# A change to a kernel

A Trainium2 kernel in raw Bass for eight cores. Each change is traced through the code before it is run; then its result is given, and at the end why.

## The inputs

From the reference program:

~~~python
D_MODEL = 1024
BATCH = 16
SEQ = 2048
DEPTH = 2
N_META = 16
HEAD_DIM = 64
N_Q_HEADS = D_MODEL // HEAD_DIM
N_KV_HEADS = N_Q_HEADS // 4
GQA_GROUP = N_Q_HEADS // N_KV_HEADS
WINDOW = 128
BLOCK = 128
POOL_WINDOWS = (2, 4, 8, 16)
N_POOL_GROUPS = len(POOL_WINDOWS)
POOL_GROUP_DIM = D_MODEL // N_POOL_GROUPS
D_FF = ((8 * D_MODEL // 3 + 255) // 256) * 256
N_MIXERS = 2
N_ATTN_LAYERS = (DEPTH + 1) // N_MIXERS
N_POOL_LAYERS = DEPTH // N_MIXERS
QKV_DIM = (N_Q_HEADS + 2 * N_KV_HEADS) * HEAD_DIM
RMS_EPS = 1e-6
NEG_INF = -1e30
kernel_name = 'hybrid_window_gqa_multiscale_pool_macaron'
def setup_inputs(seed: int = 0) -> dict:
    key = jax.random.key(seed)
    ks = jax.random.split(key, 16)
    nrm = jax.random.normal
    f32 = jnp.float32
    return {
        'x': nrm(ks[0], (BATCH, SEQ, D_MODEL), f32),
        'meta_tokens': nrm(ks[1], (N_META, D_MODEL), f32),
        'ffn_norm': 1.0 + 0.02 * nrm(ks[2], (DEPTH, 2, D_MODEL), f32),
        'w_gate_up': nrm(ks[3], (DEPTH, 2, D_MODEL, 2 * D_FF), f32) * D_MODEL ** -0.5,
        'w_down': nrm(ks[4], (DEPTH, 2, D_FF, D_MODEL), f32) * D_FF ** -0.5,
        'mixer_norm': 1.0 + 0.02 * nrm(ks[5], (DEPTH, D_MODEL), f32),
        'w_qkv': nrm(ks[6], (N_ATTN_LAYERS, D_MODEL, QKV_DIM), f32) * D_MODEL ** -0.5,
        'q_norm': 1.0 + 0.02 * nrm(ks[7], (N_ATTN_LAYERS, HEAD_DIM), f32),
        'k_norm': 1.0 + 0.02 * nrm(ks[8], (N_ATTN_LAYERS, HEAD_DIM), f32),
        'sink_logit': nrm(ks[9], (N_ATTN_LAYERS, N_Q_HEADS), f32),
        'w_o': nrm(ks[10], (N_ATTN_LAYERS, N_Q_HEADS * HEAD_DIM, D_MODEL), f32) * (N_Q_HEADS * HEAD_DIM) ** -0.5,
        'w_pool_in': nrm(ks[11], (N_POOL_LAYERS, D_MODEL, D_MODEL), f32) * D_MODEL ** -0.5,
        'w_pool_group': nrm(ks[12], (N_POOL_LAYERS, N_POOL_GROUPS, POOL_GROUP_DIM, POOL_GROUP_DIM), f32) * POOL_GROUP_DIM ** -0.5,
        'pool_scale': 1.0 + 0.02 * nrm(ks[13], (N_POOL_LAYERS, D_MODEL), f32),
        'w_pool_out': nrm(ks[14], (N_POOL_LAYERS, D_MODEL, D_MODEL), f32) * D_MODEL ** -0.5,
    }
~~~

## The kernel

This version passes the check below. Parts that the changes do not touch are left out, as marked.

~~~python
import numpy as np
from contextlib import ExitStack
import concourse.bass as bass
import concourse.mybir as mybir
from concourse.bass_utils import run_bass_kernel_spmd
F32 = mybir.dt.float32
BF16 = mybir.dt.bfloat16
AF = mybir.ActivationFunctionType
ALU = mybir.AluOpType
AX = mybir.AxisListType
D = 1024
SEQ = 2048
NM = 16
L = SEQ + NM
KC = 8
NJ = 22
EPS = 1e-6
# ... lines 18 to 21 left out
    def __init__(self, name, lo=None, hi=None, grp=None, excl=False):
# ... lines 23 to 28 left out
        self.lo = lo
        self.hi = hi
        self.ov = []
class Op:
    __slots__ = ("idx", "eng", "thr", "fn", "dur", "deps", "sem", "inc", "nbytes", "val", "end", "done", "tag")
    def __init__(self, idx, eng, thr, fn, dur, deps, sem, inc, nbytes):
        self.idx = idx
        self.eng = eng
        self.thr = thr
        self.fn = fn
        self.dur = dur
        self.deps = deps
        self.sem = sem
        self.inc = inc
        self.nbytes = nbytes
# ... lines 44 to 52 stand in the diff
        self.tag = ""
        self.bufs = []
        self.semkeys = []
    def buf(self, name, lo=None, size=None, grp=None, excl=False):
        b = Buf(name, lo, None if lo is None else lo + size, grp, excl)
        if lo is not None:
            for o in self.bufs:
                if o.lo < b.hi and b.lo < o.hi and (grp is None or o.grp != grp):
                    o.ov.append(b)
                    b.ov.append(o)
            self.bufs.append(b)
        return b
    def _add(self, eng, thr, fn, dur, reads, writes, sem, inc, nbytes, also):
# ... lines 66 to 83 left out
        op = Op(idx, eng, thr, fn, dur, deps, sem, inc, nbytes)
# ... lines 85 to 95 left out
    def op(self, eng, thr, fn, dur, reads=(), writes=(), also=False):
        return self._add(eng, thr, fn, dur, reads, writes, eng, 1, 0, also)
    def dma(self, eng, thr, semkey, items, nbytes, reads=(), writes=()):
        if semkey not in self.semkeys:
            self.semkeys.append(semkey)
        dur = (0.6 if eng == "pool" else 0.06) * len(items)
        return self._add(eng, thr, items, dur, reads, writes, semkey, 16 * len(items), nbytes, False)
# ... lines 103 to 167 left out
    def emit(self, order, block, semobj, last):
        ops = self.ops
        def run(e, h):
            known = {}
            for o in order[e]:
# ... lines 173 to 183 left out
                if o.nbytes:
                    for dst, src in o.fn:
                        h.dma_start(out=dst, in_=src).then_inc(semobj[o.sem], 16)
# ... lines 187 to 194 left out
        def _(h):
            run("pe", h)
        @block.scalar
        def _(h):
            run("act", h)
        @block.vector
        def _(h):
            run("dve", h)
        @block.gpsimd
        def _(h):
# ... lines 205 to 207 left out
def t_dve(n):
    return 0.16 + n / 960.0
def t_act(n):
    return 0.2 + n / 1200.0
KS = 4
JS = [(0, 4), (4, 8), (8, 12), (12, 17), (17, 22)]
U0 = [(0, 400), (400, 384), (784, 256)]
U1 = [(1040, 512), (1552, 512)]
# ... lines 216 to 224 stand in the diff
        return nc.dram_tensor(name, list(shape), F32, kind="ExternalInput").ap()
    xT = din("xT", [2, 128, KC, L])
    wgu = din("wgu", [4, 128, NJ, 2048])
    wd = din("wd", [4, 128, KC, NJ * 128])
    cst_d = din("cst", [128, 208])
# ... lines 230 to 234 left out
    wq_d = din("wq", [128, KC, D])
# ... lines 236 to 244 left out
    R = Rec()
    with ExitStack() as st:
        ent = st.enter_context
        TOT = 220928
        sb = ent(nc.sbuf_tensor("sb", [128, TOT // 4], F32))
        ps = ent(nc.psum_tensor("ps", [128, 8, 512], F32))
        def carve(off, nbytes, dt=F32):
            a = sb[:, off // 4:(off + nbytes) // 4]
            return a.bitcast(BF16) if dt == BF16 else a
        class Area:
            def __init__(self, base):
                self.at = base
            def take(self, nbytes, dt=F32):
                off = self.at
                self.at += (nbytes + 31) // 32 * 32
                assert self.at <= TOT, (self.at, TOT)
                return off, carve(off, nbytes, dt)
        ar = Area(0)
        _, CST = ar.take(832)
        _, IDF = ar.take(512)
        _, IDB = ar.take(256, BF16)
        _, ONE = ar.take(256, BF16)
        gains = CST[:, 0:48].rearrange("p (g k) -> p g k", k=KC)
# ... lines 268 to 273 left out
        nhalf = CST[:, 139:140]
        invc = CST[:, 140:204].rearrange("p (g e) -> p g e", e=16)
        Bc = R.buf("cst")
        BPS = [R.buf("ps%d" % i, excl=True) for i in range(8)]
        XNo, XN = ar.take(KC * 1040 * 2, BF16)
        ACo, AC = ar.take(NJ * 1040 * 2, BF16)
        NW = 5
# ... lines 281 to 297 stand in the diff
        rot = {}
        def nxt(key, n):
            v = rot.get(key, 0)
            rot[key] = (v + 1) % n
            return v
        HB = {}
        def h_new(stage, s, t0, t1):
            e = (t0, t1, [R.buf("h") for _ in range(KC)])
            HB.setdefault((stage, s), []).append(e)
            return e[2]
        def h_bufs(stage, s, t0, t1, m=None):
            if stage < 0:
                return []
            out = []
            got = 0
            for a, b, bufs in HB[(stage, s)]:
                if a < t1 and t0 < b:
                    got += min(b, t1) - max(a, t0)
                    out += bufs if m is None else [bufs[m]]
            assert got == t1 - t0, (stage, s, t0, t1, got)
            return out
        def h_ap(stage, s, t0, t1):
# ... lines 320 to 339 stand in the diff
            blk = [(min(i * m, n - m), m) for i in range(nb)]
            i = nxt("rr", 2)
            ra, bra = RA[i]
            rb, brb = RB[i]
            def mm(h):
                for j, (a, w) in enumerate(blk):
                    for k in range(kc):
                        ins = h.matmul(ps[:w, bk, 508 + j:509 + j], lhsT=Sv[:, k, a:a + w], rhs=ONE[:, 0:1], start=(k == 0), stop=(k == kc - 1))
                return ins
            R.op("pe", thr, mm, 0.09 * nb * kc, reads=[bsq, Bc], writes=[BPS[bk]])
            R.op("dve", thr, lambda h: h.tensor_scalar(out=ra[:m, 0:nb], in0=ps[:m, bk, 508:508 + nb], scalar1=1.0 / D, scalar2=EPS, op0=ALU.mult, op1=ALU.add),
                 0.2, reads=[BPS[bk]], writes=[bra])
            R.op("pool", thr, lambda h: h.tensor_tensor(out=rb[:m, 0:nb], in0=ra[:m, 0:nb], in1=nhalf[:m, :].to_broadcast([m, nb]), op=ALU.pow),
                 0.6 + 0.15 * nb, reads=[bra, Bc], writes=[brb])
            def mt(h):
                for j, (a, w) in enumerate(blk):
# ... lines 356 to 361 stand in the diff
            nt = sum(n for _, n in tiles)
            subs = subtiles(tiles)
            XV = XN[:, 0:KC * nt].rearrange("p (k t) -> p k t", k=KC)
            AV = AC[:, 0:NJ * nt].rearrange("p (j t) -> p j t", j=NJ)
            kx = ("x", nt)
            if kx not in XNB:
                XNB[kx] = [R.buf("xn", XNo, KC * 1040 * 2, "xn%d" % nt) for _ in subs]
                ACB[kx] = [[R.buf("ac", ACo + 2 * (j * nt + a - t0), 2 * n, "ac%d" % nt) for a, n in tiles] for j in range(NJ)]
# ... lines 370 to 391 stand in the diff
                w = nxt("w", NW)
                Wv = Wt[w][1][:, 0:2048].rearrange("p (g k c) -> p g k c", g=2, k=KC)
                R.dma("pool", "W", "w%d" % w, [(Wt[w][1][:, 0:2048], wgu[f, :, j, :])], 128 * 2048 * 4, reads=[H1[1][1]] if first and j == 1 else [H1[4][1]] if first and j == 2 else [], writes=[BW[w]])
                for ti, (a, n) in enumerate(tiles):
                    pg = nxt("gu", 2)
                    for g in range(2):
                        for k0 in range(0, KC, KS):
                            def mm(h, g=g, pg=pg, a=a, n=n, Wv=Wv, k0=k0):
                                for k in range(k0, k0 + KS):
                                    ins = h.matmul(ps[:, 2 * pg + g, :n], lhsT=Wv[:, g, k, :], rhs=XV[:, k, a - t0:a - t0 + n], start=(k == 0), stop=(k == KC - 1))
                                return ins
                            R.op("pe", "F", mm, t_pe(*[n] * KS), reads=[BW[w]] + xbufs(a, n), writes=[BPS[2 * pg + g]])
                    t = nxt("t", NT)
                    T = Tt[t][1]
                    R.op("act", "F", lambda h, pg=pg, n=n, T=T: h.activation(out=T[:, :n], in_=ps[:, 2 * pg, :n], func=AF.Tanh, scale=0.5),
                         t_act(n), reads=[BPS[2 * pg]], writes=[BT[t]])
                    R.op("dve", "F", lambda h, pg=pg, n=n, T=T: h.scalar_tensor_tensor(out=T[:, :n], in0=T[:, :n], scalar=1.0, in1=ps[:, 2 * pg, :n], op0=ALU.add, op1=ALU.mult),
                         t_dve(n), reads=[BT[t], BPS[2 * pg]], writes=[BT[t]])
                    R.op("dve", "F", lambda h, pg=pg, n=n, T=T, j=j, a=a: h.tensor_tensor(out=AV[:, j, a - t0:a - t0 + n], in0=T[:, :n], in1=ps[:, 2 * pg + 1, :n], op=ALU.mult),
                         t_dve(n), reads=[BT[t], BPS[2 * pg + 1]], writes=[ACB[kx][j][ti]])
            hb = h_new(dst, s, t0, t0 + nt)
            for m in range(KC):
# ... lines 414 to 420 stand in the diff
                    bk = nxt("dn", 3)
                    for j0, j1 in JS:
                        def mm(h, j0=j0, j1=j1, bk=bk, a=a, n=n, Wv=Wv):
                            for j in range(j0, j1):
                                ins = h.matmul(ps[:, bk, :n], lhsT=Wv[:, j, :], rhs=AV[:, j, a - t0:a - t0 + n], start=(j == 0), stop=(j == NJ - 1))
                            return ins
                        R.op("pe", "F", mm, t_pe(*[n] * (j1 - j0)), reads=[BW[w]] + [ACB[kx][j][ti] for j in range(j0, j1)], writes=[BPS[bk]])
                    R.op("dve", "F", lambda h, bk=bk, a=a, n=n, Rv=Rv: h.scalar_tensor_tensor(
# ... lines 429 to 437 stand in the diff
            return a, R.buf(name, off, nbytes)
        Ko, Kt = am.take(2 * L * 2, BF16)
        Kt = Kt.rearrange("p (r t) -> p r t", r=2)
        Vo, Vt = am.take(17 * 512, BF16)
        Vt = Vt.rearrange("p (b r x d) -> p b r x d", b=17, r=2, x=2)
# ... lines 443 to 445 left out
        QKV0 = am.at
        BK = [R.buf("K%d" % b, Ko, 4 * L, "K") for b in range(17)]
        BV = [R.buf("V%d" % b, Vo, 17 * 512, "V") for b in range(17)]
        aq = Area(QKV0)
        WQ, BWQ = mtake(aq, "wq", 16384, BF16)
        WQ = WQ.rearrange("p (k c) -> p k c", k=KC)
        WKV, BWKV = mtake(aq, "wkv", 8192, BF16)
# ... lines 453 to 460 stand in the diff
        KN = [mtake(aq, "kn%d" % i, 1024) for i in range(2)]
        QS = [mtake(aq, "qs%d" % i, 2048, BF16) for i in range(2)]
        CX = [mtake(aq, "cx%d" % i, 128) for i in range(2)]
        CY = [mtake(aq, "cy%d" % i, 128) for i in range(2)]
        at = Area(QKV0)
        WO, BWO = mtake(at, "wo", 16384, BF16)
        WO = WO.rearrange("p (k c) -> p k c", k=KC)
        NABS, Btab = mtake(at, "nabs", 1536)
        NABS = NABS.rearrange("p (r a) -> p r a", r=3)
        BM0, Bbm0 = mtake(at, "bm0", 512)
        BMM, Bbmm = mtake(at, "bmm", 64)
        NB0, Bnb0 = mtake(at, "nb0", 64)
        QT = [mtake(at, "qt%d" % i, 2048, BF16) for i in range(2)]
        TM = [mtake(at, "tm%d" % i, 6144) for i in range(2)]
        TMM, BTMM = mtake(at, "tmm", 2048)
        PT = [mtake(at, "pt%d" % i, 3072, BF16) for i in range(4)]
        PM = [mtake(at, "pm%d" % i, 1024, BF16) for i in range(2)]
# ... lines 478 to 489 stand in the diff
                R.op("dve", "M", lambda h: h.memset(Vm, 0.0), 0.3, writes=[BVm])
            blocks = [(0, 16)] + [(16 + 128 * i, 128) for i in range(16)]
            def qkv(b):
                ks, nk = blocks[b]
                i = b % 2
                hq, bhq = HQ[i]
                Hb = hq[:, 0:KC * nk].rearrange("p (k t) -> p k t", k=KC)
# ... lines 497 to 518 stand in the diff
                            ins = h.matmul(ps[:nk, bk, :], lhsT=xv[:, k, :], rhs=W_[:, k, c0:c0 + 512], start=(k == 0), stop=(k == KC - 1))
                        return ins
                    R.op("pe", "M", mm, t_pe(*[512] * 8), reads=[bxq, bw], writes=[BPS[bk]])
                    R.op("act", "M", lambda h, bk=bk, r0=r0: h.activation(out=raw[:nk, r0:r0 + 512], in_=ps[:nk, bk, :], func=AF.Copy),
                         t_act(512), reads=[BPS[bk]], writes=[braw], also=bk < 6)
                yield
# ... lines 525 to 534 stand in the diff
                kn, bkn = KN[i]
                qn, bqn = QN[i]
# ... lines 537 to 544 stand in the diff
                qs, bqs = QS[i]
                qv = qs[:, 0:8 * nk]
                def mk(h):
                    for r in range(2):
                        ins = h.transpose(ps[:, 6, 128 * r:128 * r + nk], kn[:nk, 128 * r:128 * r + 128], IDF[:nk, :nk])
                    return ins
                R.op("pe", "M", mk, 0.6, reads=[bkn, Bc], writes=[BPS[6]])
                tb = ps[:, 7, :].bitcast(BF16)
                def mq(h):
                    for c in range(8):
                        ins = h.transpose(tb[:, 128 * c:128 * c + nk], qn[:nk, 128 * c:128 * c + 128], IDB[:nk, :nk])
# ... lines 556 to 563 left out
                if b == 0:
                    for r in range(2):
                        for x in range(2):
                            lo = 64 * x
# ... lines 568 to 629 left out
                    def mm(h, bks=bks, kks=kks, nk=nk):
                        for x in range(2):
                            ins = h.matmul(ps[:nk, bks[x], :W], lhsT=Kt[64 * x:64 * x + 64, p, kks:kks + nk], rhs=qv[64 * x:64 * x + 64, p * W:p * W + W], start=True, stop=True)
                        return ins
# ... lines 634 to 662 left out
                    def mm(h, r=r, kb=kb, last=last):
                        for bk in (6, 7):
                            for x in range(2):
                                kv = 2 * p + x
                                if r == 0:
                                    w = (Vm if bk == 6 else ONE[:, 0:64])[32 * kv:32 * kv + 32, :]
                                    ins = h.matmul(ps[64 * x:64 * x + 64, bk, :W], lhsT=w, rhs=pm[32 * kv:32 * kv + 32, :W], start=True, stop=False,
                                                   tile_position=(32 * kv, 64 * x))
                                else:
                                    nk = blocks[kb][1]
                                    w = Vt[:nk, kb, p, x, :] if bk == 6 else ONE[:nk, 0:64]
                                    pt = PT[o["pt"][x]][0]
                                    ins = h.matmul(ps[64 * x:64 * x + 64, bk, :W], lhsT=w, rhs=pt[:nk, (r - 1) * 512:(r - 1) * 512 + W], start=False, stop=last,
                                                   tile_position=(0, 64 * x))
                        return ins
                    R.op("pe", "M", mm, t_pe(W, W) + 0.2, reads=[BVm, bpm, Bc] if r == 0 else [BV[kb], Bc] + [PT[i][1] for i in o["pt"]], writes=[BPS[6], BPS[7]])
                    o["next"] = r + 1
            def pv_out(o):
                W = 4 * o["nq"]
                ri = nxt("rd", 2)
                rd, brd = RD[ri]
# ... lines 684 to 691 left out
            def fin(o, ri):
                b, nq, p = o["b"], o["nq"], o["p"]
                W = 4 * nq
                rd, brd = RD[ri]
                g0 = 0 if b == 0 else (b - 1) // 2 * 256 + 16
                ng = 16 if b == 0 else 256
                ov = OT[:, 0:8 * ng].rearrange("p (c t) -> p c t", c=8)
                a0 = blocks[b][0] - g0
                od, bod = OD[ri]
                first_o = p == 0 and (b == 0 or b % 2 == 1)
                R.op("dve", "M", lambda h: h.tensor_tensor(
                    out=ov[:, 4 * p:4 * p + 4, a0:a0 + nq], in0=od[:, :W].rearrange("p (g a) -> p g a", g=4), in1=rd[:, :W].rearrange("p (g a) -> p g a", g=4), op=ALU.mult),
                    t_dve(W), reads=[bod, brd], writes=[BOT], also=not first_o)
                if p == 1 and b % 2 == 0:
                    oproj(g0, ng, ov)
# ... lines 707 to 713 stand in the diff
                    def mm(h, m=m, bk=bk):
                        for c in range(8):
                            ins = h.matmul(ps[:, bk, :ng], lhsT=WO[:, c, 128 * m:128 * m + 128], rhs=ov[:, c, :], start=(c == 0), stop=(c == 7))
                        return ins
# ... lines 718 to 724 stand in the diff
            for qb, p in work:
                cur = scores(qb, p, prev)
                if fins is not None:
                    fin(*fins)
                fins = None
# ... lines 730 to 737 left out
        ap_ = Area(MIX)
        WI, BWI = mtake(ap_, "wi", 16384, BF16)
        WI = WI.rearrange("p (k c) -> p k c", k=KC)
        WP, BWP = mtake(ap_, "wp", 16384, BF16)
        WP = WP.rearrange("p (k c) -> p k c", k=KC)
# ... lines 743 to 755 stand in the diff
        WT, BWT = mtake(aw, "wt", 16384, BF16)
        WT = WT.rearrange("p (k c) -> p k c", k=KC)
        WG, BWG = mtake(aw, "wg", 4096, BF16)
        WG = WG.rearrange("p (k c) -> p k c", k=KC)
        SC, BSC = mtake(aw, "sc", 4096)
        def poolmix(s):
            src, dst = 3, 4
# ... lines 763 to 767 left out
            for m in range(KC):
                for gg in range(2):
                    bk = 4 + nxt("p", 4)
                    def mm(h, m=m, gg=gg, bk=bk):
                        for g2 in range(2):
                            g = 2 * gg + g2
                            for kk in range(2):
                                ins = h.matmul(ps[:, bk, 256 * g2:256 * g2 + 256], lhsT=WT[:, 2 * g + kk, 128 * m:128 * m + 128], rhs=WG[:, 2 * g + kk, :],
                                               start=(kk == 0), stop=(kk == 1))
                        return ins
# ... lines 778 to 802 stand in the diff
                    hw = 1 << g
                    ui = ch % 2
                    U, bu = UU[ui]
                    bk = 4 + nxt("p", 4)
                    def mm(h, ch=ch, bk=bk, n=n, Xv=Xv):
                        for k in range(KC):
                            ins = h.matmul(ps[:, bk, :n], lhsT=WI[:, k, 128 * ch:128 * ch + 128], rhs=Xv[:, k, :], start=(k == 0), stop=(k == KC - 1))
                        return ins
# ... lines 811 to 818 left out
                    cur, bcur = U, bu
# ... lines 820 to 822 left out
                    while w_ <= hw:
                        T, bt = TT[lv % 2]
                        ln -= w_
                        R.op("dve", "M", lambda h, cur=cur, T=T, w_=w_, ln=ln: h.tensor_tensor(out=T[:, 0:ln], in0=cur[:, 0:ln], in1=cur[:, w_:w_ + ln], op=ALU.add),
                             t_dve(ln), reads=[bcur], writes=[bt])
                        cur, bcur = T, bt
                        w_ *= 2
# ... lines 830 to 836 stand in the diff
                        R.op("dve", "M", lambda h, U=U, ch=ch, hw=hw, Pv=Pv: h.tensor_tensor(out=Pv[:, ch, 0:hw], in0=PS_[:, 0:hw], in1=U[:, 8:8 + hw], op=ALU.subtract),
                             0.15, reads=[BPSM, bu], writes=[BPL[ch]])
                    if o1 == L and hw > 1:
                        nr = hw - 1
                        tb = no - nr
                        R.op("dve", "M", lambda h, cur=cur, g=g, hw=hw, nr=nr, tb=tb: h.tensor_tensor(out=PS_[:, 0:nr], in0=cur[:, 8 + tb - hw:8 + tb - hw + nr], in1=invc[:, g, 8:8 + nr], op=ALU.mult),
                             0.15, reads=[bcur, Bc], writes=[BPSM])
# ... lines 844 to 846 left out
                for m in range(KC):
                    ri = nxt("pr", 6)
                    rv, brv = PR[ri]
                    R.dma("sp", "ML", "pr%d" % ri, [(rv[:, 0:no], h_ap(src, s, o0, o1)[:, m, :])], 128 * no * 4, reads=h_bufs(src, s, o0, o1, m), writes=[brv])
                    bk = 4 + nxt("p", 4)
                    def mm(h, m=m, bk=bk, no=no, Pv=Pv):
                        for c in range(8):
                            ins = h.matmul(ps[:, bk, :no], lhsT=WP[:, c, 128 * m:128 * m + 128], rhs=Pv[:, c, :], start=(c == 0), stop=(c == 7))
                        return ins
# ... lines 856 to 862 stand in the diff
            for tiles in ((U0L if f == 3 else U0), U1):
                ffn_unit(s, f, tiles, src, dst)
        ffn(0, 0)
        ffn(1, 0)
        attention(0, True)
# ... lines 868 to 880 left out
        sems = {k: ent(nc.semaphore("s_" + k)) for k in ["pe", "act", "dve", "pool", "sp"]}
# ... lines 882 to 967 left out
    for core in range(8):
# ... lines 969 to 977 left out
    res = run_bass_kernel_spmd(nc, in_maps, core_ids=list(range(8)))
    out = np.empty((16, SEQ, D), f)
    for core in range(8):
# ... lines 981 to 983 left out
~~~

## The check

Each version is built for the chip and then run in the instruction-level simulator with its race detector on. The run must end, and the outputs must be finite and agree with the reference within bounds. A version can fail by a data race, a semaphore race, a deadlock, NaN or inf, wrong values, a read of memory that it has not written, or a refusal by the build. The simulator fills memory that was never written with NaN and refuses most reads of bytes that still belong to an earlier tile. The race detector takes semaphore waits and drains, with what follows from them, as order. Queue order serves between TensorE's matmuls and transposes, except in the row-tile case below; on another engine it does not order a compute instruction's write after an earlier compute instruction's read, whatever the distance. It also counts as data races, when nothing orders them, two engines on one PSUM bank and 32-partition quadrant, reads included; two matmuls from different row tiles of one tiling mode into one bank and quadrant; and two Pool instructions in which different Q7 cores both read or both write the same 16 partitions, the cores being counted from each operand's start partition. A wait on an engine's compute instruction covers its earlier compute instructions. Most reads of SBUF or PSUM bytes last written under another tensor's name are refused, padding included.

## Change 1, to the kernel above

~~~diff
--- before.py
+++ after.py
@@ -44,9 +44,9 @@
         self.val = None
         self.end = None
         self.done = False
-PRIO = {"C": 0, "MW": 1, "MQ": 1, "ML": 1, "MS": 2, "M": 3, "N": 4, "NL": 5, "R": 6, "S": 7, "W": 8, "F": 9}
+PRIO = {"C": 0, "Q": 5, "MW": 1, "MQ": 1, "MT": 4, "ML": 1, "MS": 2, "M": 3, "N": 4, "NL": 5, "R": 6, "S": 7, "W": 8, "F": 9}
 SEMLAT = 0.15
-LEAD = {("dve", "F"): 0.3, ("act", "F"): 0.3}
+LEAD = {}
 class Rec:
     def __init__(self):
         self.ops = []
@@ -216,9 +216,11 @@
 U0L = [(16, 512), (528, 512)]
 def subtiles(tiles):
     t0 = tiles[0][0]
-    n = sum(x for _, x in tiles)
-    s = 208 if n == 1040 else 256
-    return [(t0 + i, s) for i in range(0, n, s)]
+    if t0 == 0:
+        return [(0, 144), (144, 256), (400, 256), (656, 256), (912, 128)]
+    return [(t0 + i, 256) for i in range(0, 1024, 256)]
+def blocks_of(t0, t1):
+    return [(b, a, n) for b, a, n in [(0, 0, 16)] + [(i + 1, 16 + 128 * i, 128) for i in range(16)] if t0 <= a < t1]
 def build_program(ffns=4):
     nc = bass.Bass("TRN2", target_bir_lowering=False, dynamic_dma_scratch_size=8192)
     def din(name, shape):
@@ -281,17 +283,26 @@
         Wt = [ar.take(5632, BF16) for _ in range(NW)]
         NR = 3
         Rt = [ar.take(4160) for _ in range(NR)]
-        HNs = [(ar.take(8192)[1], R.buf("hn")) for _ in range(2)]
+        HN = (ar.take(8192)[1], R.buf("hn"))
         NT = 2
         Tt = [ar.take(2048) for _ in range(NT)]
-        SQo, SQ = ar.take(4096, BF16)
-        _, SA = ar.take(2048)
+        SQo, SQ = ar.take(4160, BF16)
+        FA = (ar.take(4160)[1], R.buf("fa"))
+        FS = [(ar.take(2080, BF16)[1], R.buf("fs")) for _ in range(2)]
+        MC, RC, BRC = {}, {}, {}
+        for k in range(5):
+            for s_ in range(2):
+                x = ar.take(136)[1]
+                MC[(k, s_)], RC[(k, s_)] = x[:, 0:17], x[:, 17:34]
+                BRC[(k, s_)] = [R.buf("rc") for _ in range(17)]
         RA = [(ar.take(32)[1], R.buf("ra")) for _ in range(2)]
         RB = [(ar.take(32)[1], R.buf("rb")) for _ in range(2)]
         BW = [R.buf("w%d" % i) for i in range(NW)]
         BR = [R.buf("r%d" % i) for i in range(NR)]
+        Rt.append((SQo, carve(SQo, 4160)))
+        BR.append(R.buf("r3", SQo, 4160))
         BT = [R.buf("t%d" % i) for i in range(NT)]
-        BSQ, BSA = R.buf("sq"), R.buf("sa")
+        BSQ = R.buf("sq", SQo, 4160)
         XNB = {}
         ACB = {}
         MIX = ar.at
@@ -320,20 +331,61 @@
             return xT[s, :, :, t0:t1] if stage < 0 else hd[stage][s][:, :, t0:t1]
         H1 = [(carve(MIX + 12288 * i, 8192), R.buf("h1_%d" % i, MIX + 12288 * i, 8192)) for i in range(5)]
         S1 = [(carve(MIX + 12288 * i + 8192, 4096, BF16), R.buf("s1_%d" % i, MIX + 12288 * i + 8192, 4096)) for i in range(5)]
-        H1[0] = HNs[1]
+        H1[0] = HN
         for i in range(5):
-            Hv = H1[i][0][:, 0:KC * 208].rearrange("p (k t) -> p k t", k=KC)
-            R.dma("sp", "C", "h1_%d" % i, [(Hv, xT[0, :, :, 208 * i:208 * i + 208])], 128 * KC * 208 * 4, writes=[H1[i][1]])
+            a, n = subtiles(U0)[i]
+            Hv = H1[i][0][:, 0:KC * n].rearrange("p (k t) -> p k t", k=KC)
+            R.dma("sp", "C", "h1_%d" % i, [(Hv, xT[0, :, :, a:a + n])], 128 * KC * n * 4, writes=[H1[i][1]])
             if i == 0:
                 R.dma("sp", "C", "cst", [(CST, cst_d), (IDF, idn_d)], 150000, writes=[Bc])
         R.op("dve", "C", lambda h: h.memset(ONE, 1.0), 0.2, writes=[Bc], also=True)
         R.op("act", "C", lambda h: h.activation(out=SQ[:, 0:8], in_=ONE[:, 0:8], func=AF.Tanh), 1.5, reads=[Bc], writes=[BSQ])
         R.op("dve", "C", lambda h: h.tensor_copy(out=IDB, in_=IDF), 0.2, reads=[Bc], writes=[Bc])
-        def add_chunks(Sv, n, thr, bsq, sa, bsa):
-            av = sa[:, 0:2 * n].rearrange("p (k t) -> p k t", k=2)
-            for o, x, y, rd, wr, m in ((av, Sv[:, 0:2, :], Sv[:, 2:4, :], [bsq], bsa, 2 * n), (av, av, Sv[:, 4:6, :], [bsq, bsa], bsa, 2 * n),
-                                       (av, av, Sv[:, 6:8, :], [bsq, bsa], bsa, 2 * n), (Sv[:, 0, :], av[:, 0, :], av[:, 1, :], [bsa], bsq, n)):
-                R.op("pool", thr, lambda h, o=o, x=x, y=y: h.tensor_tensor(out=o, in0=x, in1=y, op=ALU.add), 0.3 + m * 0.0019, reads=rd, writes=[wr])
+        def stats(key, t0, t1, acc, bacc, bk, thr):
+            bl = blocks_of(t0, t1)
+            mc, rc, brc = MC[key], RC[key], [BRC[key][b] for b, _, _ in bl]
+            def mm(h):
+                for i, (b, a, n) in enumerate(bl):
+                    ins = h.matmul(ps[:n, bk, 500 + i:501 + i], lhsT=acc[:, a - t0:a - t0 + n], rhs=ONE[:, 0:1], start=True, stop=True)
+                return ins
+            R.op("pe", thr, mm, 0.07 * len(bl) + 0.1, reads=[bacc, Bc], writes=[BPS[bk]])
+            for i0, i1 in ([(0, 1)] if bl[0][2] == 16 else []) + [(sum(x[2] == 16 for x in bl), len(bl))]:
+                if i0 < i1:
+                    n, b = bl[i0][2], bl[i0][0]
+                    R.op("dve", thr, lambda h, i0=i0, i1=i1, n=n, b=b: h.tensor_scalar(
+                        out=mc[:n, b:b + i1 - i0], in0=ps[:n, bk, 500 + i0:500 + i1], scalar1=1.0 / D, scalar2=EPS, op0=ALU.mult, op1=ALU.add),
+                        0.2, reads=[BPS[bk]], writes=brc[i0:i1])
+                    R.op("pool", thr, lambda h, i0=i0, i1=i1, n=n, b=b: h.tensor_tensor(
+                        out=rc[:n, b:b + i1 - i0], in0=mc[:n, b:b + i1 - i0], in1=nhalf[:n, :].to_broadcast([n, i1 - i0]), op=ALU.pow),
+                        0.6 + 0.17 * (i1 - i0), reads=brc[i0:i1] + [Bc], writes=brc[i0:i1])
+        def square_add(m, src, bsrc, n, acc, ring, name, thr):
+            a_, ba = acc
+            if m == 0:
+                R.op("act", thr, lambda h: h.activation(out=a_[:, :n], in_=src, func=AF.Square), t_act(n), reads=[bsrc], writes=[ba])
+                return None
+            q_, bq = ring[nxt(name, 2)]
+            R.op("act", thr, lambda h: h.activation(out=q_[:, :n], in_=src, func=AF.Square), t_act(n), reads=[bsrc], writes=[bq])
+            o_, bo = (a_, ba) if m < KC - 1 else (q_, bq)
+            R.op("pool", thr, lambda h: h.tensor_tensor(out=o_[:, :n], in0=a_[:, :n], in1=q_[:, :n], op=ALU.add), 0.25 + 0.00145 * n, reads=[ba, bq], writes=[bo])
+            return q_, bq
+        def rows(key, t0, t1, bk, thr):
+            rc = RC[key]
+            todo = []
+            at = 0
+            for b, a, n in blocks_of(0, L):
+                if a < t1 and t0 < a + n:
+                    lo = max(0, t0 - a) // 32 * 32
+                    hi = min(n, t1 - a)
+                    todo.append((b, lo, hi, at))
+                    if not at:
+                        skip = t0 - (a + lo)
+                    at += hi - lo
+            def mt(h):
+                for b, lo, hi, at in todo:
+                    ins = h.transpose(ps[:, bk, at:at + hi - lo], rc[lo:hi, b:b + 1].to_broadcast([hi - lo, 128]), IDF[lo:hi, lo:hi])
+                return ins
+            R.op("pe", thr, mt, 0.22 * len(todo), reads=[BRC[key][x[0]] for x in todo] + [Bc], writes=[BPS[bk]])
+            return skip
         def rms_rows(Sv, n, bk, thr, bsq, kc=1):
             nb = -(-n // 128)
             m = -(-n // nb)
@@ -356,6 +408,7 @@
                     ins = h.transpose(ps[:, bk, a:a + w], rb[:w, j:j + 1].to_broadcast([w, 128]), IDF[:w, :w])
                 return ins
             R.op("pe", thr, mt, 0.25 * nb, reads=[brb, Bc], writes=[BPS[bk]])
+        late = []
         def ffn_unit(s, f, tiles, src, dst):
             t0 = tiles[0][0]
             R.tag = "ffn%d.%d.%d" % (s, f, t0 > 600)
@@ -370,22 +423,24 @@
             bx = XNB[kx]
             first = (s, f, t0) == (0, 0, 0)
             for i, (a, n) in enumerate(subs):
-                hi = i if first else nxt("hn", 2)
-                (hn, bhn), (sq, bsq), nb = (HNs[hi], (SQ, BSQ), 3) if not first else (H1[i], S1[i], 3 + 4 * (i % 2))
+                (hn, bhn), (sq, bsq), nb = (HN, (SQ, BSQ), 3) if not first else (H1[i], S1[i], 3 + 4 * (i % 2))
                 Hv = hn[:, 0:KC * n].rearrange("p (k t) -> p k t", k=KC)
                 Sv = sq[:, 0:KC * n].rearrange("p (k t) -> p k t", k=KC)
                 if not first:
-                    R.dma("sp", "NL", "hn%d" % hi, [(Hv, h_ap(src, s, a, a + n))], 128 * KC * n * 4, reads=h_bufs(src, s, a, a + n), writes=[bhn])
-                for q in range(2):
-                    R.op("act", "N", lambda h, Hv=Hv, Sv=Sv, q=q: h.activation(out=Sv[:, 4 * q:4 * q + 4, :], in_=Hv[:, 4 * q:4 * q + 4, :], func=AF.Square),
-                         t_act(4 * n), reads=[bhn], writes=[bsq], also=q > 0)
-                if not first:
-                    add_chunks(Sv, n, "N", bsq, SA, BSA)
-                rms_rows(Sv, n, nb, "N", bsq, KC if first else 1)
+                    R.dma("sp", "NL", "hn", [(Hv, h_ap(src, s, a, a + n))], 128 * KC * n * 4, reads=h_bufs(src, s, a, a + n), writes=[bhn])
+                if src < 0:
+                    for q in range(2):
+                        R.op("act", "N", lambda h, Hv=Hv, Sv=Sv, q=q: h.activation(out=Sv[:, 4 * q:4 * q + 4, :], in_=Hv[:, 4 * q:4 * q + 4, :], func=AF.Square),
+                             t_act(4 * n), reads=[bhn], writes=[bsq], also=q > 0)
+                    rms_rows(Sv, n, nb, "N", bsq, KC)
+                else:
+                    rows((src, s), a, a + n, nb, "N")
                 for k in range(KC):
                     R.op("dve", "N", lambda h, k=k, a=a, n=n, Hv=Hv, nb=nb: h.scalar_tensor_tensor(
                         out=XV[:, k, a - t0:a - t0 + n], in0=Hv[:, k, :], scalar=gains[:, f, k:k + 1], in1=ps[:, nb, :n], op0=ALU.mult, op1=ALU.mult),
                         t_dve(n), reads=[bhn, BPS[nb], Bc], writes=[bx[i]], also=k > 0)
+            if late:
+                late.pop()()
             def xbufs(a, n):
                 return [bx[i] for i, (c, m) in enumerate(subs) if c < a + n and a < c + m]
             for j in range(NJ):
@@ -414,7 +469,7 @@
                 w = nxt("w", NW)
                 Wv = Wt[w][1][:, 0:2816].rearrange("p (j c) -> p j c", j=NJ)
                 R.dma("pool", "W", "w%d" % w, [(Wt[w][1][:, 0:2816], wd[f, :, m, :])], 128 * 2816 * 4, writes=[BW[w]])
-                r = nxt("r", NR)
+                r = nxt("r", NR if src < 0 else NR + 1)
                 Rv = Rt[r][1][:, 0:nt]
                 R.dma("sp", "R", "rl%d" % r, [(Rv, h_ap(src, s, t0, t0 + nt)[:, m, :])], 128 * nt * 4, reads=h_bufs(src, s, t0, t0 + nt, m), writes=[BR[r]])
                 for ti, (a, n) in enumerate(tiles):
@@ -429,9 +484,13 @@
                         out=Rv[:, a - t0:a - t0 + n], in0=ps[:, bk, :n], scalar=0.25, in1=Rv[:, a - t0:a - t0 + n], op0=ALU.mult, op1=ALU.add),
                         t_dve(n), reads=[BPS[bk], BR[r]], writes=[BR[r]], also=ti > 0)
                 if dst < 5:
+                    acc = square_add(m, Rv, BR[r], nt, FA, FS, "fs", "Q")
+                if dst < 5:
                     R.dma("sp", "S", "rs%d" % r, [(hd[dst][s][:, m, t0:t0 + nt], Rv)], 128 * nt * 4, reads=[BR[r]], writes=[hb[m]])
                 else:
                     R.dma("sp", "S", "rs%d" % r, [(outT[s, :, m, t0 - NM:t0 - NM + nt], Rv)], 128 * nt * 4, reads=[BR[r]], writes=[hb[m]])
+            if dst < 5:
+                late.append(lambda: stats((dst, s), t0, t0 + nt, *acc, 3, "Q"))
         am = Area(MIX)
         def mtake(area, name, nbytes, dt=F32):
             off, a = area.take(nbytes, dt)
@@ -453,8 +512,6 @@
         WKV = WKV.rearrange("p (k c) -> p k c", k=KC)
         HQ = [mtake(aq, "hq%d" % i, KC * 128 * 4) for i in range(2)]
         RAW = [mtake(aq, "raw%d" % i, 6144) for i in range(2)]
-        QA, BQA = mtake(aq, "qa", 1024)
-        SB = [mtake(aq, "sb%d" % i, 2048, BF16) for i in range(2)]
         XQ = [mtake(aq, "xq%d" % i, 2048, BF16) for i in range(2)]
         SF, BSF = mtake(aq, "sf", 2560, BF16)
         QN = [mtake(aq, "qn%d" % i, 2048, BF16) for i in range(2)]
@@ -478,12 +535,14 @@
         RD = [mtake(at, "rd%d" % i, 2048) for i in range(2)]
         OD = [mtake(at, "od%d" % i, 2048) for i in range(2)]
         OT, BOT = mtake(at, "ot", 8 * 256 * 2, BF16)
-        RS = [mtake(at, "res%d" % i, 1024) for i in range(8)]
+        RS = [mtake(at, "res%d" % i, 1024) for i in range(6)]
+        OA = mtake(at, "oa", 1024)
+        OS = [mtake(at, "os%d" % i, 512, BF16) for i in range(2)]
         BQD = [[R.buf("qd") for _ in range(17)] for _ in range(2)]
         def attention(s, first):
             src, dst = 0, 1
             R.tag = "qkv%d" % s
-            R.dma("pool", "MW", "mwq", [(WQ, wq_d)], 128 * 8192 * 4, reads=[XNB[("x", 1040)][4]] if first else [], writes=[BWQ])
+            R.dma("pool", "MW", "mwq", [(WQ, wq_d)], 128 * 8192 * 4, writes=[BWQ])
             R.dma("pool", "MW", "mwkv", [(WKV, wkv_d)], 128 * 4096 * 4, writes=[BWKV])
             if first:
                 R.op("dve", "M", lambda h: h.memset(Km, 0.0), 0.3, writes=[BKm])
@@ -497,22 +556,15 @@
                 R.dma("sp", "ML", "hq%d" % i, [(Hb, h_ap(src, s, ks, ks + nk))], 128 * KC * nk * 4, reads=h_bufs(src, s, ks, ks + nk), writes=[bhq])
                 yield
                 raw, braw = RAW[i]
-                sb_, bsb = SB[i]
-                sv = sb_[:, 0:KC * nk].rearrange("p (k t) -> p k t", k=KC)
                 xq_, bxq = XQ[i]
                 xv = xq_[:, 0:KC * nk].rearrange("p (k t) -> p k t", k=KC)
-                R.op("act", "M", lambda h: h.activation(out=sv, in_=Hb, func=AF.Square), t_act(8 * nk), reads=[bhq], writes=[bsb])
                 R.op("dve", "M", lambda h: h.tensor_tensor(out=xv, in0=Hb, in1=gains[:, 4, :].rearrange("p (k o) -> p k o", o=1).to_broadcast([128, KC, nk]), op=ALU.mult),
                      t_dve(8 * nk), reads=[bhq, Bc], writes=[bxq])
-                add_chunks(sv, nk, "M", bsb, QA, BQA)
                 yield
-                R.op("pe", "M", lambda h: h.matmul(ps[:nk, 7, 0:1], lhsT=sv[:, 0, :], rhs=ONE[:, 0:1], start=True, stop=True), 0.1, reads=[bsb, Bc], writes=[BPS[7]])
                 cx, bcx = CX[i]
                 cy, bcy = CY[i]
-                R.op("dve", "M", lambda h: h.tensor_scalar(out=cx[:nk, 20:21], in0=ps[:nk, 7, 0:1], scalar1=1.0 / D, scalar2=EPS, op0=ALU.mult, op1=ALU.add),
-                     0.2, reads=[BPS[7]], writes=[bcx])
-                R.op("dve", "M", lambda h: h.tensor_scalar(out=cx[:nk, 21:22], in0=cx[:nk, 20:21], scalar1=64.0 * EPS, scalar2=None, op0=ALU.mult),
-                     0.2, reads=[bcx], writes=[bcx])
+                R.op("dve", "M", lambda h: h.tensor_scalar(out=cx[:nk, 20:21], in0=MC[(src, s)][:nk, b:b + 1], scalar1=64.0 * EPS, scalar2=None, op0=ALU.mult),
+                     0.2, reads=[BRC[(src, s)][b]], writes=[bcx])
                 for bk, W_, bw, c0, r0 in ((6, WKV, BWKV, 0, 1024), (4, WQ, BWQ, 0, 0), (5, WQ, BWQ, 512, 512)):
                     def mm(h, bk=bk, W_=W_, c0=c0):
                         for k in range(KC):
@@ -525,10 +577,10 @@
                 R.op("act", "M", lambda h: h.activation(out=SF[:nk, :], in_=raw[:nk, 0:1280], func=AF.Square), t_act(1280), reads=[braw], writes=[BSF])
                 R.op("dve", "M", lambda h: h.tensor_reduce(out=cx[:nk, 0:20], in_=SF[:nk, :].rearrange("p (h d) -> p h d", d=64), axis=AX.X, op=ALU.add),
                      t_dve(1280), reads=[BSF, bcx], writes=[bcx])
-                R.op("dve", "M", lambda h: h.tensor_scalar(out=cx[:nk, 0:20], in0=cx[:nk, 0:20], scalar1=cx[:nk, 21:22], scalar2=None, op0=ALU.add),
+                R.op("dve", "M", lambda h: h.tensor_scalar(out=cx[:nk, 0:20], in0=cx[:nk, 0:20], scalar1=cx[:nk, 20:21], scalar2=None, op0=ALU.add),
                      0.2, reads=[bcx], writes=[bcx])
-                R.op("pool", "M", lambda h: h.tensor_tensor(out=cy[:nk, 0:21], in0=cx[:nk, 0:21], in1=nhalf[:nk, :].to_broadcast([nk, 21]), op=ALU.pow),
-                     3.7, reads=[bcx, Bc], writes=[bcy])
+                R.op("pool", "M", lambda h: h.tensor_tensor(out=cy[:nk, 0:20], in0=cx[:nk, 0:20], in1=nhalf[:nk, :].to_broadcast([nk, 20]), op=ALU.pow),
+                     4.4, reads=[bcx, Bc], writes=[bcy])
                 yield
                 R.op("dve", "M", lambda h: h.tensor_tensor(out=cy[:nk, 0:20], in0=cy[:nk, 0:20], in1=cvec[:nk, :], op=ALU.mult),
                      0.2, reads=[bcy, Bc], writes=[bcy])
@@ -537,8 +589,8 @@
                 R.op("dve", "M", lambda h: h.tensor_tensor(out=kn[:nk, :].rearrange("p (h d) -> p h d", d=64), in0=raw[:nk, 1024:1280].rearrange("p (h d) -> p h d", d=64),
                                                            in1=cy[:nk, 16:20].rearrange("p (h o) -> p h o", o=1).to_broadcast([nk, 4, 64]), op=ALU.mult),
                      t_dve(256), reads=[braw, bcy], writes=[bkn])
-                R.op("act", "M", lambda h: h.activation(out=Vt[:nk, b, :, :, :].rearrange("p r x d -> p (r x d)"), in_=raw[:nk, 1280:1536], func=AF.Identity, scale=cy[:nk, 20:21]),
-                     t_act(256) + 0.1, reads=[braw, bcy], writes=[BV[b]])
+                R.op("act", "M", lambda h: h.activation(out=Vt[:nk, b, :, :, :].rearrange("p r x d -> p (r x d)"), in_=raw[:nk, 1280:1536], func=AF.Identity, scale=RC[(src, s)][:nk, b:b + 1]),
+                     t_act(256) + 0.1, reads=[braw, BRC[(src, s)][b]], writes=[BV[b]])
                 R.op("dve", "M", lambda h: h.tensor_tensor(out=qn[:nk, :].rearrange("p (h d) -> p h d", d=64), in0=raw[:nk, 0:1024].rearrange("p (h d) -> p h d", d=64),
                                                            in1=cy[:nk, 0:16].rearrange("p (h o) -> p h o", o=1).to_broadcast([nk, 16, 64]), op=ALU.mult),
                      t_dve(1024), reads=[braw, bcy], writes=[bqn])
@@ -707,7 +759,7 @@
             def oproj(g0, ng, ov):
                 hb = h_new(dst, s, g0, g0 + ng)
                 for m in range(KC):
-                    ri = nxt("res", 8)
+                    ri = nxt("res", 6)
                     rv, brv = RS[ri]
                     R.dma("sp", "ML", "res%d" % ri, [(rv[:, 0:ng], h_ap(src, s, g0, g0 + ng)[:, m, :])], 128 * ng * 4, reads=h_bufs(src, s, g0, g0 + ng, m), writes=[brv])
                     bk = 4 + nxt("s", 2)
@@ -718,7 +770,9 @@
                     R.op("pe", "M", mm, t_pe(*[ng] * 8), reads=[BWO, BOT], writes=[BPS[bk]])
                     R.op("dve", "M", lambda h, bk=bk, rv=rv: h.tensor_tensor(out=rv[:, 0:ng], in0=ps[:, bk, :ng], in1=rv[:, 0:ng], op=ALU.add),
                          t_dve(ng), reads=[BPS[bk], brv], writes=[brv])
+                    acc = square_add(m, rv[:, 0:ng], brv, ng, OA, OS, "os", "MT")
                     R.dma("sp", "MS", "ress%d" % ri, [(hd[dst][s][:, m, g0:g0 + ng], rv[:, 0:ng])], 128 * ng * 4, reads=[brv], writes=[hb[m]])
+                stats((dst, s), g0, g0 + ng, *acc, 4 + nxt("s", 2), "MT")
             work = [(qb, p) for qb in range(-1, 16) for p in range(2)]
             prev = None
             fins = None
@@ -743,13 +797,13 @@
         tmpo = ap_.at
         HP, BHP = mtake(ap_, "hp", KC * 430 * 4)
         XP, BXP = mtake(ap_, "xp", KC * 430 * 2, BF16)
-        SP_, BSP = mtake(ap_, "sp", KC * 430 * 2, BF16)
         PLo, PL = ap_.take(KC * 414 * 2, BF16)
         BPL = [R.buf("pl%d" % i, PLo, KC * 414 * 2, "PL") for i in range(KC)]
         UU = [mtake(ap_, "u%d" % i, 1792) for i in range(2)]
         TT = [mtake(ap_, "tt%d" % i, 1792) for i in range(2)]
         PR = [mtake(ap_, "pr%d" % i, 1664) for i in range(6)]
-        PA, BPA = mtake(ap_, "pa", 3456)
+        PA = mtake(ap_, "pa", 1600)
+        PQ = [mtake(ap_, "pq%d" % i, 800, BF16) for i in range(2)]
         PS_, BPSM = mtake(ap_, "psm", 128)
         print(ap_.at, at.at, aq.at)
         aw = Area(tmpo)
@@ -778,25 +832,20 @@
                     R.op("pe", "M", mm, t_pe(*[256] * 4), reads=[BWT, BWG], writes=[BPS[bk]])
                     R.op("dve", "M", lambda h, m=m, gg=gg, bk=bk: h.tensor_tensor(out=WI[:, m, 512 * gg:512 * gg + 512], in0=ps[:, bk, :], in1=SC[:, 512 * gg:512 * gg + 512], op=ALU.mult),
                          t_dve(512), reads=[BPS[bk], BSC], writes=[BWI], also=m + gg > 0)
-            outs = [(0, 413), (413, 826), (826, 1239), (1239, 1652), (1652, 2064)]
+            outs = [(0, 272), (272, 656), (656, 1040), (1040, 1424), (1424, 1808), (1808, 2064)]
             for o0, o1 in outs:
                 no = o1 - o0
                 i0, i1 = max(0, o0 - 8), min(L, o1 + 8)
                 n = i1 - i0
                 Hv = HP[:, 0:KC * n].rearrange("p (k t) -> p k t", k=KC)
-                Sv = SP_[:, 0:KC * n].rearrange("p (k t) -> p k t", k=KC)
                 Xv = XP[:, 0:KC * n].rearrange("p (k t) -> p k t", k=KC)
                 Pv = PL[:, 0:KC * no].rearrange("p (k t) -> p k t", k=KC)
                 R.dma("sp", "ML", "hp", [(Hv, h_ap(src, s, i0, i1))], 128 * KC * n * 4, reads=h_bufs(src, s, i0, i1), writes=[BHP])
-                for q in range(4):
-                    R.op("act", "M", lambda h, q=q, Hv=Hv, Sv=Sv: h.activation(out=Sv[:, 2 * q:2 * q + 2, :], in_=Hv[:, 2 * q:2 * q + 2, :], func=AF.Square),
-                         t_act(2 * n), reads=[BHP], writes=[BSP], also=q > 0)
                 bk = 4 + nxt("p", 4)
-                add_chunks(Sv, n, "M", BSP, PA, BPA)
-                rms_rows(Sv, n, bk, "M", BSP)
+                sk = rows((src, s), i0, i1, bk, "M")
                 for k in range(KC):
-                    R.op("dve", "M", lambda h, k=k, n=n, Hv=Hv, Xv=Xv, bk=bk: h.scalar_tensor_tensor(
-                        out=Xv[:, k, :], in0=Hv[:, k, :], scalar=gains[:, 5, k:k + 1], in1=ps[:, bk, :n], op0=ALU.mult, op1=ALU.mult),
+                    R.op("dve", "M", lambda h, k=k, n=n, Hv=Hv, Xv=Xv, bk=bk, sk=sk: h.scalar_tensor_tensor(
+                        out=Xv[:, k, :], in0=Hv[:, k, :], scalar=gains[:, 5, k:k + 1], in1=ps[:, bk, sk:sk + n], op0=ALU.mult, op1=ALU.mult),
                         t_dve(n), reads=[BHP, BPS[bk], Bc], writes=[BXP], also=k > 0)
                 for ch in range(KC):
                     g = ch // 2
@@ -830,7 +879,7 @@
                         lv += 1
                     R.op("dve", "M", lambda h, cur=cur, U=U, ch=ch, hw=hw, no=no, Pv=Pv: h.scalar_tensor_tensor(
                         out=Pv[:, ch, :], in0=cur[:, 8 - hw:8 - hw + no], scalar=0.5 / hw, in1=U[:, 8:8 + no], op0=ALU.mult, op1=ALU.subtract),
-                        t_dve(no), reads=[bcur, bu, BSP], writes=[BPL[ch]])
+                        t_dve(no), reads=[bcur, bu], writes=[BPL[ch]])
                     if o0 == 0:
                         R.op("dve", "M", lambda h, cur=cur, g=g, hw=hw: h.tensor_tensor(out=PS_[:, 0:hw], in0=cur[:, 8 - hw:8], in1=invc[:, g, 0:hw], op=ALU.mult),
                              0.15, reads=[bcur, Bc], writes=[BPSM])
@@ -856,7 +905,9 @@
                     R.op("pe", "M", mm, t_pe(*[no] * 8), reads=[BWP] + BPL, writes=[BPS[bk]])
                     R.op("dve", "M", lambda h, bk=bk, rv=rv, no=no: h.tensor_tensor(out=rv[:, 0:no], in0=ps[:, bk, :no], in1=rv[:, 0:no], op=ALU.add),
                          t_dve(no), reads=[BPS[bk], brv], writes=[brv])
+                    acc = square_add(m, rv[:, 0:no], brv, no, PA, PQ, "pq", "MT")
                     R.dma("sp", "MS", "prs%d" % ri, [(hd[dst][s][:, m, o0:o1], rv[:, 0:no])], 128 * no * 4, reads=[brv], writes=[hb[m]])
+                stats((dst, s), o0, o1, *acc, 4 + nxt("p", 4), "MT")
         def ffn(s, f):
             src = (-1, 1, 2, 4)[f]
             dst = (0, 2, 3, 5)[f]
~~~

### Trace

1. Hunks in order.
 - PRIO gains "Q" and "MT"; LEAD is emptied.
 - `subtiles` is cut on block edges; `blocks_of` is new.
 - HN becomes one slot. SQ grows to 4160 bytes and doubles as residual slot 3. New: FA, FS, MC, RC, BRC.
 - New helpers `stats`, `square_add`, `rows`; `add_chunks` goes.
 - FFN: norms use `rows` when src >= 0; `late` delays the stats; the residual ring is 3 or 4 slots.
 - - Attention: the squares, QA and SB go; cx and cy each lose a column; RS 8 to 6; OA and OS are new.
 - The `mwq` DMA loses one read.
 - - Poolmix: new `outs`, SP gone, PA cut to 1600 bytes and PQ new, `rows` with offset `sk`.

2. Shared space. Before: 2 x 8192 + 4096 + 2048 = 22528 bytes. After: 8192 + 4160 + 4160 + 2 x 2080 = 20672, plus ten takes of 136 rounded to 160 = 1600, so 22272. MIX moves down by 256. In `at`, minus 2048, plus 1024 and 2 x 512, is zero. `aq` and `ap_` shrink. The space fits.

3. Slot sizes. A sub of 256 needs 8 x 256 x 4 = 8192 in HN or H1 and 4096 in SQ or S1: it fits. FA holds 1040 fp32, FS 1040 bf16. OA and OS hold 256. PA holds 400 fp32 and PQ 400 bf16 against `no` of 384. HP is sized for 430 against n = 400. MC and RC are words 0..16 and 17..33 of 34.

4. Subs. U0: 0+144, +256, +256, +256, +128 = 1040, five subs. U1 and U0L: four of 256. `XNB` makes one buffer per sub, and `("x", 1024)` has the same relative cuts for both users. `xbufs` goes by overlap. First unit, n = 144 in `rms_rows`: nb = 2, m = 72, blocks (0,72), (72,72). All are covered.

5. Does slot 3 of Rt collide with SQ? Both name SQo: `BR.append(R.buf("r3", SQo, 4160))` and `BSQ = R.buf("sq", SQo, 4160)`. With grp None, `buf` cross-links them in `ov`. Units with src < 0 use `NR`, so slot 3 starts with src = 1. How `_add` consumes `ov` is left out, though the aliased mixer areas rest on the same links. The new keys rl3 and rs3 enter `semkeys` through `dma`.

6. `square_add`, FFN. m = 0: ACT writes FA. m = 1: ACT writes FS[0], Pool adds into FA. m = 7: Pool writes the bf16 slot `q_` from FA and `q_`, and that slot is returned. The next write of that slot comes in a later unit, recorded after `late.pop()()`, so the PE read precedes it in the record and `bq` carries the dependency. All operands are SBUF, legal for Pool, starting at partition 0, so each Q7 core stays on its own partitions.

7. `stats` for t0 = 0: nine blocks, columns 500..508. Pairs are (0,1) with n = 16 and (1,9) with n = 128. Every PSUM byte read by DVE was written by the matmuls. U1: eight blocks, pair (0,8). Attention group 0: pair (0,1) only, since (1,1) fails `i0 < i1`. Each matmul has start and stop, so a cleared bit harms no open sum. Pool reads mc and writes rc under `brc`.

8. `late` order. ffn(0,0) unit 1 appends; ffn(1,0) unit 0 pops it before attention(0). Thus stage 0 of sequence 0 is whole before `MC[(src, s)]` is read. For f = 2 after f = 1 of one sequence: unit 0 reads blocks 0..8, popped one unit earlier; unit 1 reads blocks 9..16, popped after unit 0's norms. At most one entry is pending. Would attention(1) or poolmix come with the last unit's stats unpopped? The call list is left out; with any FFN unit in between, the pop is done. No failure can be asserted from this.

9. Attention values. Old cx[21] was (mean + eps) x 64 eps; new cx[20] is MC x 64 eps, and MC is mean + eps. Old cy[20] was (mean + eps)^-0.5; RC is the same. V uses RC with `BRC` in reads. The 20-wide pow reads 0:20, all written by the reduce and the add. The removed bank 7 matmul had no other reader.

10. The `mwq` read of XNB goes. Does WQ now overwrite H1 or S1 early? H1[1..4] and S1 have lo and size at MIX, so BWQ's write is linked to their readers in the same way as any alias. The removed read was an extra delay on the fifth norm.

11. Poolmix with `rows`. First trip i0 = 0, i1 = 280: blocks 0,1,2 and rows 0:8 of block 3; at = 0,16,144,272; skip 0. Middle trip i0 = 264, i1 = 664: block 2 gives lo = 120//32*32 = 96, hi = 128; three full blocks; then rows 0:8 of block 5. Total 32 + 384 + 8 = 424 columns; sk = 264 - 240 = 24, and 24 + 400 = 424. Last trip i0 = 1800: rows 96:128, then two full blocks, 288 columns, sk 24 and n 264. The bank holds 512, and every column read is written.

12. Row tiles. The middle trip writes one bank from a 32-row tile at partition 96, and later from a 32-row tile at partition 0 (K = 8), both onto all four quadrants. Is this a collision across row tiles? Between them stand three K = 128 transposes, another tiling mode occupying every row. Queue order holds tile 96 before the full ones and these before tile 0; the Trainium skill's TensorE page states that matmuls start and complete in program order. The two small tiles are never adjacent. Across `rows` calls a DVE read of the bank intervenes. A detector judging the pair alone could still report it, so some risk stays.

13. Is start partition 96 legal for an operand without `tile_position`? That TensorE page allows 0/32/64/96, and both `rc[96:128]` and `IDF[96:128, 96:128]` start there. Whether the builder derives the tile at 96 unaided is unseen; the passing `pv` code gives it explicitly for 32*kv.

14. PL regions with changing `no`: 272 then 384, so channel 0 of the next chunk covers part of old channel 1. Each projection reads `[BWP] + BPL`, all eight, so any new PL write waits for all old reads. The dropped BSP read guarded no PL byte.

15. RC rows. Stage 1, 2, 3 and 4 entries are written once per block and sequence, so no rewrite races a reader. Block 0 is read only on rows 0:16. Stage 4 chunks start on block edges 272, 656, 1040, 1424 and 1808, so each block gets its statistics exactly once.

16. Weighing. No certain fault stands. The riskiest access is the poolmix `rows` transpose from partitions 96:128 and then 0:8 into one bank; the full-array transposes in the same `for b, lo, hi, at in todo` loop separate them. A pass is forecast, with a bank race report or a builder refusal at partition 96 as the remaining dangers.

Verdict before the run: it passes the check (chance of passing: 62 in 100).

### Result

The version failed with a data race.

~~~text
PsumBankConflict: PSUM bank conflict (core 0): PE WRITE(ps) and the earlier PE WRITE(ps) both use PSUM bank 6, partitions 0-31, and nothing orders them: the earlier instruction is PE instruction #14279 and engine PE is only synchronized with PE instructions through #14262. PSUM collision: two Tensor Engine matmuls from different row tiles (stationary operands at SBUF partitions 96 and 0, tiling mode 32x128) write the same PSUM bank quadrant (partitions 0-127 and 0-127) without ordering. The PE array runs different row tiles of one tiling mode concurrently; on trn2 this is NRT error 1004 (PSUM_COLLISION) at 4 or more fp32 columns per matmul and silently wrong sums at 1-2 columns.
Prior Instruction I-18579 :  PE Matmult out=[dt.float32@ps_set+3072:[[4096, 128], [1, 32]]] in=[dt.float32@sb_set+5302576:[[55232, 32], [1, 32]], dt.float32@sb_set+5334947:[[55232, 32], [0, 128]]] start_tensor_calc=True stop_tensor_calc=True is_transpose=True tile_size=(32, 128) tile_position=(96, 0) 
Current Instruction I-18583 :  PE Matmult out=[dt.float32@ps_set+3488:[[4096, 128], [1, 8]]] in=[dt.float32@sb_set+208:[[55232, 8], [1, 8]], dt.float32@sb_set+32679:[[55232, 8], [0, 128]]] start_tensor_calc=True stop_tensor_calc=True is_transpose=True tile_size=(32, 128) tile_position=(0, 0)  update:S[s_pe]++1
~~~

## Trying a fix

Step 12 names it: in a middle poolmix trip, `rows` writes I-18579 from tile (96, 0) and I-18583 from (0, 0), both mode 32x128, into bank 6. Rounding `lo` to 64 puts the leading piece in another mode; full 128 rows would need 520 columns.

~~~diff
--- before.py
+++ after.py
@@ -375,5 +375,5 @@
             for b, a, n in blocks_of(0, L):
                 if a < t1 and t0 < a + n:
-                    lo = max(0, t0 - a) // 32 * 32
+                    lo = max(0, t0 - a) // 64 * 64
                     hi = min(n, t1 - a)
                     todo.append((b, lo, hi, at))
~~~

Offset 120 now gives `lo` 64: a 64-row tile at partition 64, against a 32-row tile at 0 for the tail, with full-array transposes between. Columns total 64 + 384 + 8 = 456, under 512, and `skip` 56 plus 400 ends there. FFN pieces keep `lo` 0. The added rows of `rc` are already written. The risks are a detector that compares tiles of different modes, or a later fault; a pass is likelier. Chance of passing: 80 in 100.

The patched version passed the check.

The run confirms that the check accepts the 64-row leading tile and that no later fault was hidden; the patched version was not run on a chip. Under the rule for one tiling mode the pair is cured, but no wait is added: rows 64:128 and 0:8 still write one bank in queue order. It gives up no part of the change, only transposing 32 more columns per affected trip. No other printed place needs mending.

## Why change 1 failed

The deciding rule comes from the check as stated and from the message: queue order does not serve across row tiles of one tiling mode that write one bank and quadrant. The intervening full-array transposes carry no semaphore wait. Before the change, the transposes in `rms_rows` all started at partition 0, so one bank never met two different row tiles there.

On a chip it is unclear. The Trainium skill's PSUM page measures error 1004 for different row tiles in one bank, but its TensorE page has matmuls start and complete in program order. Neither measures small tiles separated by full-array ones. Not run.

The trace in hindsight. Step 12 found the exact pair and closed it wrongly: "Between them stand three K = 128 transposes, another tiling mode occupying every row." It assumed that a full-array instruction orders the tiles on either side, although the check excepts row tiles from queue order and names only waits and drains as order. It leaned on the TensorE page's in-order statement and did not weigh the PSUM page's warning that software must synchronise row tiles. One look inside `mt` would have decided it: a single `R.op` runs the whole loop, so no wait can stand between its transposes. Step 12 even noted that a detector judging the pair could report it, and step 16 left that as a residual risk.

Step 11 misnames a block: token 656 starts block 6, not block 5; its 424 columns and skip of 24 are right for the failing version, and in the patched version they become 456 and 56. Step 13's doubt is answered by the message, which shows that the builder places the tile at 96 unaided.

To carry over. When a change makes matmul or transpose operands of at most 64 rows start at different partitions, list each one's row tile, tiling mode, PSUM bank and quadrants. Two different row tiles of one tiling mode writing one bank and quadrant need a wait or an explicit drain between them under this check, and full-array matmuls in between do not count as either.
